# A change to a kernel

A Trainium2 kernel in Tile. Each change is traced through the code before it is run; then its result is given, and at the end why.

## The inputs

From the reference program:

~~~python
D_MODEL = 1024
BATCH = 1
SEQ = 256
DEPTH = 2
N_META = 16
N_A_LAYERS = DEPTH // 2
N_B_LAYERS = DEPTH - N_A_LAYERS
CONV_W = 3
N_HEADS = 8
QK_NOPE_DIM = 128
QK_ROPE_DIM = 64
V_DIM = 128
Q_RANK = 384
KV_RANK = 256
ROPE_THETA = 10000.0
Q_BLOCK = 128
N_GROUPS = 8
EXPERTS_PER_GROUP = 8
N_EXPERTS = N_GROUPS * EXPERTS_PER_GROUP
TOP_K_IN_GROUP = 2
D_EXPERT = 256
EXPERT_BLOCK = 128
NORM_EPS = 1e-6
MIX_WIDTH = 2 * D_MODEL
HEAD_DIM = 128
HGRN_WIDTH = MIX_WIDTH // 2
NSA_WIDTH = MIX_WIDTH - HGRN_WIDTH
HGRN_HEADS = HGRN_WIDTH // HEAD_DIM
NSA_HEADS = NSA_WIDTH // HEAD_DIM
NSA_KV_GROUPS = 2
NSA_HEADS_PER_GROUP = NSA_HEADS // NSA_KV_GROUPS
KV_WIDTH = NSA_KV_GROUPS * HEAD_DIM
N_BRANCHES = 3
HGRN_CHUNK = 64
CMP_BLOCK = 32
CMP_STRIDE = 16
SEL_BLOCK = 64
N_SELECT = 16
WINDOW = 512
ROPE_THETA_2 = 500000.0
ROT_DIM = HEAD_DIM // 4
FORCE_SCORE = 1e4
IN_COLS = sum(IN_SPLITS)
_drawn_inputs = setup_inputs
def setup_inputs(seed=0):
    out = dict(first_inputs(seed))
    for name, value in second_inputs(seed + 1).items():
        if name != "x":
            out[name + "_2"] = value
    return out
def setup_inputs(seed=0):
    import zlib
    import numpy as np
    out = dict(_drawn_inputs(seed))
    spreads = {}
    factors = {'kv_norm_g': 6.676,
     'ckv_norm_g': 6.503,
     'cq_norm_g': 8.0,
     'cmp_pos_k_2': 8.0,
     'cmp_b1_k_2': 64.0,
     'cmp_b1_v_2': 8.0}
    for name, (base, spread) in spreads.items():
        noise = np.random.default_rng([zlib.crc32(name.encode()), seed]).standard_normal(out[name].shape)
        drawn = base * np.exp(spread * noise) if base else spread * noise
        out[name] = __import__('jax').numpy.asarray(drawn.astype(out[name].dtype))
    for name, factor in factors.items():
        out[name] = (out[name] * factor).astype(out[name].dtype)
    return out
~~~

## The kernel

This version passes the check below. Parts that the changes do not touch are left out, as marked.

~~~python
from contextlib import ExitStack, contextmanager
from itertools import chain
import numpy as np
import concourse.bass as bass
import concourse.tile as tile
from concourse import mybir
from concourse.bass import ds
F32 = mybir.dt.float32
BF16 = mybir.dt.bfloat16
F32R = mybir.dt.float32r
I32 = mybir.dt.int32
U32 = mybir.dt.uint32
AF = mybir.ActivationFunctionType
ALU = mybir.AluOpType
AX = mybir.AxisListType
PSUM = bass.MemoryType.PSUM
D = 1024
KT = 8
S = 256
META = 16
T = META + S
TILES = ((0, 16), (16, 128), (144, 128))
NE = 64
FE = 256
CAP = 32
BIG = 512
MAXOV = 16
EPS = 1e-6
NEG = -1e30
WSLOT = KT * T
WBUFS = 20
LEVELS = (64, 32, 16, 8, 4, 2)
SPLITS = (("hq", 1024), ("hf", 1024), ("hi", 1024), ("hz", 1024), ("nq", 1024), ("kc", 256), ("vc", 256),
          ("ks", 256), ("vs", 256), ("kw", 256), ("vw", 256), ("ng", 24), ("nz", 1024))
OFF = {}
_o = 0
for _n, _w in SPLITS:
    OFF[_n] = _o
    _o += _w
def const_arrays():
    f = np.float32
    p = np.arange(128)
    c0, c1, c2 = {}, {}, {}
    c0["ident"] = np.eye(128)
    c0["ones"] = np.ones((128, 128))
    stack = np.zeros((128, CAP))
    stack[p, p % CAP] = 1
    c1["stack"] = stack
    c1["iota1"] = np.tile(np.arange(1, CAP + 1)[None], (128, 1))
    c1["emask"] = (p[:, None] // CAP == np.arange(4)[None])
    c1["pcol1"] = p[:, None] + np.ones((1, 1))
    c1["iota64"] = np.tile(np.arange(64)[None], (128, 1))
    c1["thr"] = np.tile(CAP * np.arange(1, 9)[None], (128, 1))
    ev, cv = np.meshgrid(np.arange(64), np.arange(1, 9), indexing="ij")
    c1["ovbase"] = np.tile((ev * BIG + cv * CAP).reshape(1, -1), (128, 1))
    c1["before"] = (p[:, None] < p[None, :])
    inv = f(10000.0) ** (-np.arange(0, 64, 2, dtype=f) / f(64))
    ang = (np.arange(T, dtype=f)[:, None] * inv[None, :]).astype(f)
    cos, sin = np.cos(ang).T, np.sin(ang).T
    c1["cosa"] = np.concatenate([cos, cos, cos, cos], 0)
    c1["sina"] = np.concatenate([-sin, sin, -sin, sin], 0)
    perm = np.zeros((128, 128))
    sw = (p // 64) * 64 + (p % 64 + 32) % 64
    perm[sw, p] = 1
    c1["perm"] = perm
    tri = np.where(p[None, :] <= p[:, None], 0.0, NEG)
    c1["mask"] = np.concatenate([np.zeros((128, T - 128)), tri], 1)
    stk = np.zeros((128, CAP))
    stk[p, p % CAP] = 1
    c2["stack"] = stk
    c2["mask"] = np.concatenate([np.zeros((128, 128)), tri], 1)
    n = np.arange(16)
    for b in range(2):
        c2[f"cm{b}"] = np.where((n[None, :] < 15) & (16 * n[None, :] + 31 <= p[:, None] + 128 * b), 0.0, NEG)
    c2["cval"] = np.stack([(p >= 31), np.ones(128)], 1)
    half = 16
    inv = f(500000.0) ** (f(-2.0) * np.arange(half, dtype=f) / f(32))
    for nm, pos in (("b", np.arange(S)), ("c", np.minimum(16 * n + 31, S - 1))):
        ang = (pos.astype(f)[:, None] * inv[None, :]).astype(f)
        cos, sin = np.cos(ang).T, np.sin(ang).T
        z = np.zeros((96, len(pos)))
        c2["cos" + nm] = np.concatenate([cos, cos, z + 1], 0)
        c2["sin" + nm] = np.concatenate([-sin, sin, z], 0)
    for L in LEVELS:
        t = p.reshape(-1, 2, L)[:, 1].reshape(1, 64)
# ... lines 86 to 100 left out
class Builder:
# ... lines 102 to 106 left out
    def wload(self, src, kt, cols):
        w = self.wp.tile([128, WSLOT], F32, name="w", tag="w")
# ... lines 109 to 111 left out
    def wload_flat(self, src):
        w = self.wp.tile([128, WSLOT], F32, name="w", tag="w")[:, :KT * 256]
        self.nc.sync.dma_start(out=w, in_=src)
        return w
    def wload_four(self, src):
        w = self.wp.tile([128, WSLOT], F32, name="w", tag="w")[:, :KT * 256]
        self.nc.sync.dma_start(out=w.rearrange("p (e k m) -> p e k m", e=4, k=2), in_=src)
        return w
    def half(self, name, dt=F32):
        if name in self.halves:
            return self.halves.pop(name)
        w = self.wp.tile([128, WSLOT], dt, name=name, tag="w")
        self.halves[name] = w[:, 1024:2048]
        return w[:, :1024]
    def slot(self, name, n=T, dt=F32):
        w = self.wp.tile([128, WSLOT], dt, name=name, tag="w")
        return w[:, :KT * n].rearrange("p (k t) -> p k t", k=KT)
# ... lines 129 to 132 left out
    def take(self):
# ... lines 134 to 136 left out
        self.ahead(self.depth)
        return w
    def make_plan(self):
# ... lines 140 to 145 left out
        def moe(layer, following):
# ... lines 147 to 169 left out
        moe(0, first_mla)
# ... lines 171 to 177 left out
        for half in range(2):
            for g in range(2):
                dense(a["w_o"][0, 512 * half:512 * half + 512], 512 * g, 512)
        moe(1, lambda: [dense(a["w_in_2"][0], OFF["hq"] + c, 256) for c in (0, 256)])
        for l in range(2):
# ... lines 183 to 190 left out
            for half in range(2):
                for g in range(4):
                    s = a["w_out_2"][l, 1024 * half:1024 * half + 1024]
# ... lines 194 to 196 left out
        self.depth = DEPTH['conv']
# ... lines 198 to 213 left out
    def banked(self, name, **tags):
        self.banks = tags
        return self.tc.tile_pool(name=name, bufs=1, space=PSUM)
# ... lines 217 to 245 left out
    def pair(self):
        return [self.wp.tile([128, WSLOT], F32R, name="w" + x, tag="w") for x in "hl"]
# ... lines 248 to 253 left out
    def split_rope(self, w, g):
        pair = [self.half("wk", F32R).rearrange("p (k j c) -> p k j c", k=KT, j=2) for _ in range(2)]
# ... lines 256 to 265 left out
    def split_x(self, name, src, n, g=None, new=None):
        l, h = self.slot(name, n, F32R), self.slot(name + "h", n, F32R)
# ... lines 268 to 333 left out
    def build(self):
        nc, tc, a = self.nc, self.tc, self.a
        with ExitStack() as st:
# ... lines 337 to 339 left out
            self.wp = st.enter_context(tc.tile_pool(name="wp", bufs=WBUFS))
            with ExitStack() as s1:
                self.start(st, s1)
                self.conv()
                self.dump("h1", self.hT)
                if self.stop == "conv":
                    return
                self.moe(0)
                self.dump("h2", self.hT)
                if self.stop == "moe0":
                    return
                self.mla()
                self.dump("h3", self.hT)
                if self.stop == "mla":
                    return
                self.moe(1)
                self.dump("h4", self.hT)
                if self.stop == "moe1":
                    return
            self.block2()
    def load_consts(self, pool, i):
        c = pool.tile([128, self.a[f"const{i}"].shape[1]], F32, name=f"const{i}")
        self.nc.sync.dma_start(out=c, in_=self.a[f"const{i}"])
        self.c.update({k: c[:, o:o + n] for k, (o, n) in self.lays[i].items()})
    def start(self, st, s1):
        nc, tc, a = self.nc, self.tc, self.a
        self.kp = kp = st.enter_context(tc.tile_pool(name="kp", bufs=1))
        self.cp = cp = s1.enter_context(tc.tile_pool(name="c1", bufs=1))
        self.c, self.vec = {}, {}
        self.mark("load")
        self.exp_ln()
        self.hT = self.slot("hT")
        with self.banked("ldp", mm=4) as self.pp:
            xs = []
            for i, (t0, n) in enumerate(TILES):
                x = self.half("x")
                nc.sync.dma_start(out=x[:n], in_=a["meta_tokens"] if i == 0 else a["x"][0, t0 - META:t0 - META + n])
                xs.append(x[:n])
                if i == 0:
                    self.load_consts(kp, 0)
            self.ident, self.ones = self.c["ident"], self.c["ones"]
            self.eps = kp.tile([128, 1], F32, name="eps")
            nc.vector.memset(self.eps, EPS)
            self.three = kp.tile([128, 1], F32, name="three")
            nc.vector.memset(self.three, 1.5)
            self.load_vectors(0, (
                ("mix", a["norm_mix_g"]), ("ffn", a["norm_ffn_g"]), ("conv", a["conv_w"][0, :, 0, :]),
                ("kv", a["kv_norm_g"]), ("fin", a["final_norm_g"]), ("ckv", a["ckv_norm_g"]), ("cq", a["cq_norm_g"])))
            self.ahead(self.depth)
            for k in range(KT):
                p = self.bank()
                for (t0, n), x in zip(TILES, xs):
                    nc.tensor.transpose(p[:, t0:t0 + n], x[:, 128 * k:128 * k + 128], self.ident[:n, :n])
                self.copy(self.hT[:, k], p[:, :T])
    def load_vectors(self, i, table):
        nc = self.nc
        raw = self.cp.tile([128, 128], F32, name="raw", tag="raw")
        cols = self.kp.tile([128, 128], F32, name=f"vec{i}")
        o = 0
        for name, v in table:
            L = v.shape[0] if len(v.shape) == 2 else 1
            n = int(np.prod(v.shape)) // 128
            rows = v.rearrange("(k p) -> k p" if len(v.shape) == 1 else "l (k p) -> (l k) p", p=128)
            nc.sync.dma_start(out=raw[o:o + n], in_=rows)
            for l in range(L):
                self.vec[name + (str(l) if len(v.shape) == 2 else "")] = cols[:, o + l * n // L:o + (l + 1) * n // L]
            o += n
        p = self.bank()
        nc.tensor.transpose(p[:, :o], raw[:o], self.ident[:o, :o])
        self.copy(cols[:, :o], p[:, :o])
    def start_more(self):
        nc, a, cp = self.nc, self.a, self.cp
        self.load_vectors(1, (
            ("pre", a["pre_norm_2"]), ("post", a["post_norm_2"]), ("lb", a["hgrn_lb_logits_2"]),
            ("out", a["hgrn_out_norm_2"]), ("b1k", a["cmp_b1_k_2"]), ("b1v", a["cmp_b1_v_2"])))
        self.gpk = []
        for l in range(2):
            self.gpk.append(cp.tile([128, KT], F32, name=f"gpk{l}"))
            nc.sync.dma_start(out=self.gpk[l], in_=a["norm_ffn_g"][l].rearrange("(p k) -> p k", k=KT))
        self.gg = self.kp.tile([128, KT], F32, name="gg")
        nc.vector.tensor_mul(self.gg, self.vec["fin"], self.vec["pre0"])
        self.lower_bounds(self.kp)
        self.load_consts(cp, 1)
        self.ones16 = cp.tile([128, 128], BF16, name="ones16")
        nc.gpsimd.tensor_copy(self.ones16, self.ones)
        self.before16 = cp.tile([128, 128], BF16, name="before16")
        nc.gpsimd.tensor_copy(self.before16, self.c["before"])
    def only2(self, hT):
        nc, tc = self.nc, self.tc
        with ExitStack() as st:
            self.make_plan()
            self.wp = st.enter_context(tc.tile_pool(name="wp", bufs=WBUFS))
            self.halves = {}
            with ExitStack() as s1:
                self.start(st, s1)
                with self.banked("ldp", mm=4) as self.pp:
                    self.start_more()
            self.ready = []
            self.plan_i = self.taken = 12 + 4 + 192 + 14 + 192
            nc.scalar.dma_start(out=self.hT, in_=hT)
            self.block2()
    def add_h(self, k, ps, t0=0):
        self.nc.vector.tensor_add(self.hT[:, k, t0:], self.hT[:, k, t0:], ps)
    def conv(self):
        nc, tc, a = self.nc, self.tc, self.a
        V = nc.vector
        self.mark("conv")
        with tc.tile_pool(name="cv", bufs=1) as cp, self.banked("cvp", mm=5, lg=1, tp=2) as self.pp:
            new = self.scratch(cp)[1]
            hn = self.split_x("hn", self.hT, T, self.vec["mix0"], new)
            self.presplit(2)
            cw = [self.vec[f"conv{s}"] for s in range(3)]
            r, r2 = [cp.tile([128, T], F32, name=nm) for nm in ("r", "r2")]
            yh, yl = self.slot("yh", T, F32R), self.slot("yl", T, F32R)
            for g in range(4):
                if g == 1:
                    self.start_more()
                cs = cp.tile([128, 2, T], F32, name="cs", bufs=2)
                z = cp.tile([128, 2, T + 2], F32, name="z", bufs=2)
# ... lines 459 to 490 left out
    def router(self, layer, new, lgt, tpt):
        nc, V, a = self.nc, self.nc.vector, self.a
        self.layer = layer
        self.tiles = TILES[layer:]
# ... lines 495 to 497 left out
        rt = self.cp.tile([128, KT, 72], F32, name="rt", tag="rt")
        nc.scalar.dma_start(out=rt[:, :, 0:8], in_=a["w_grp"][layer].rearrange("(k p) e -> p k e", p=128))
        nc.scalar.dma_start(out=rt[:, :, 8:72], in_=a["w_exp"][layer].rearrange("(k p) e -> p k e", p=128))
        with self.in_order(V, after=True):
            V.tensor_tensor(out=rt, in0=rt, in1=g[:, :, None].to_broadcast([128, KT, 72]), op=ALU.mult)
        self.hp = [[self.half("hp0" if n < 128 else "hp", F32R).rearrange("t (k p) -> t k p", k=KT) for _ in "hl"]
                   for _, n in self.tiles]
# ... lines 505 to 525 left out
        lgs = self.cp.tile([72, T], F32, name="lgs", tag="lgs")[:, :nT]
        self.copy(lgs, lg[:72, :nT], "a")
        pl = self.bank(tpt)
        self.L = self.cp.tile([128, 3, 72], F32, name="L", tag="L")
# ... lines 530 to 534 left out
        self.ssum = self.cp.tile([128, 3], F32, name="ssum", tag="ssum")
# ... lines 536 to 563 left out
        def tl(name, shape, dt=F32):
            p = mp if name in ("cm", "code", "counts", "wt", "g5") else rp
            return p.tile(shape, dt, name=name, tag=name)
# ... lines 567 to 574 left out
    def choose(self, mp, tl):
        nc, c = self.nc, self.c
        V = nc.vector
        tiles, b0, nt, nT = self.tiles, self.b0, len(self.tiles), self.nT
# ... lines 579 to 590 left out
        oh = tl("oh", [128, nt, 8])
        i64 = c["iota64"]
        V.tensor_tensor(out=oh, in0=i64[:, None, 0:8].to_broadcast([128, nt, 8]),
                        in1=gf.to_broadcast([128, nt, 8]), op=ALU.is_equal)
        tmp = tl("tmp8", [128, nt, 8, 8])
        V.tensor_tensor(out=tmp, in0=L[:, :, 8:72].rearrange("p i (g e) -> p i e g", g=8),
                        in1=oh[:, :, None, :].to_broadcast([128, nt, 8, 8]), op=ALU.mult)
# ... lines 598 to 630 left out
        tiles, nt, i64 = self.tiles, len(self.tiles), c["iota64"]
# ... lines 632 to 678 left out
    def overflow(self, mp, counts):
        nc, c = self.nc, self.c
        V = nc.vector
        big = self.slot("ovl", 256).rearrange("p k t -> p (k t)")
# ... lines 683 to 707 left out
    def gather(self, sel, nE, tag="pa", eng=None):
        M = CAP * nE
        xg = self.slot("xg", M)
        kb = 2 if nE > 1 else KT
        for k0 in range(0, KT, kb):
            self.gather2(xg, k0, kb, sel, M, tag, eng)
        return xg
    def gather2(self, xg, k0, kb, sel, M, tag, eng):
        p = self.bank(tag)
        for k in range(k0, k0 + kb):
            pairs = [(i, a) for i in range(len(self.tiles)) for a in range(2)]
            for i, a in pairs:
                self.mm(p[:, M * (k - k0):M * (k - k0) + M], self.hp[i][a][:, k], sel[:, i],
                        (i, a) == pairs[0], (i, a) == pairs[-1])
        for k in range(k0, k0 + kb):
            self.copy(xg[:, k], p[:, M * (k - k0):M * (k - k0) + M], eng, self.gpk[self.layer][:, k:k + 1])
    def enter(self, sel, take):
        xg, ws, pg = self.slot("xg", 8 * CAP), take(), self.bank("pg")
        for i in range(KT // 2 + 1):
            if i < KT // 2:
                self.gather2(xg, 2 * i, 2, sel, 8 * CAP, "pa", "a")
            for k in range(2):
                for e in range(4 if i else 0):
                    r = CAP * e
                    self.mm(pg[r:r + CAP, :256], xg[:, 2 * i - 2 + k, r:r + CAP], ws[i - 1][:, 512 * e + 256 * k:512 * e + 256 * k + 256],
                            i == 1 and k == 0, i == KT // 2 and k == 1)
        return xg, pg
    def gate_up(self, mp, xg, o, rcol, take, nE, pg=None):
        nc = self.nc
        M = CAP * nE
        first = int(pg is not None)
        pg = pg if first else self.bank("pg")
        for j in range(first, 2):
            ws = take()
            for k in range(KT):
                for e in range(nE):
                    r = CAP * e
                    self.mm(pg[r:r + CAP, 256 * j:256 * j + 256], xg[:, k, o + r:o + r + CAP], ws[e][:, 256 * k:256 * k + 256],
                            k == 0, k == KT - 1)
        sg = mp.tile([128, 256], F32, name="sg", tag="sg", bufs=2)
        nc.scalar.activation(out=sg[:M], in_=pg[:M, :256], func=AF.Silu, scale=rcol[:M])
        nc.vector.tensor_tensor(out=sg[:M], in0=sg[:M], in1=pg[:M, 256:], op=ALU.mult)
        return sg
    def down(self, mp, sg, selT, gcol, take, nE, by_expert=False):
        nc = self.nc
        M = CAP * nE
        pt = self.bank("pt")
        for c in range(2):
            nc.tensor.transpose(pt[:, M * c:M * c + M], sg[:M, 128 * c:128 * c + 128], self.ident[:M, :M])
        st = mp.tile([128, 2, 128], F32, name="st", tag="st", bufs=2)
        self.copy(st[:, :, :M], pt[:, :2 * M].rearrange("p (c m) -> p c m", c=2), "v")
        pd = [self.bank("pd") for _ in range(2)]
        ws = take()
        order = [(h, c, e) for h in range(2) for c in range(2) for e in range(nE)]
        if by_expert:
            order.sort(key=lambda x: x[2])
        for h, c, e in order:
            self.mm(pd[h][CAP * e:CAP * e + CAP], st[:, c, CAP * e:CAP * e + CAP], ws[e][:, c, 512 * h:512 * h + 512],
                    c == 0, c == 1)
        oh, ol = [self.half("o" if nE > 1 else "o1", F32R) for _ in "hl"]
        for h in range(2):
            d = slice(512 * h, 512 * h + 512)
            nc.scalar.activation(out=oh[:M, d], in_=pd[h][:M], func=AF.Identity, scale=gcol[:M])
            nc.vector.scalar_tensor_tensor(ol[:M, d], pd[h][:M], gcol[:M], oh[:M, d].bitcast(F32), op0=ALU.mult, op1=ALU.subtract)
        for k in range(KT):
            p = self.bank("pc")
            for a, o in enumerate((oh, ol)):
                self.mm(p[:, :self.nT], o[:M, 128 * k:128 * k + 128], selT, a == 0, a == 1)
            self.add_h(k, p[:, :self.nT], self.b0)
    def moe(self, layer):
        self.mark(f"route{layer}")
        self.depth = DEPTH["moe"] + layer
        self.ahead(self.depth)
        nc, tc, c = self.nc, self.tc, self.c
        V = nc.vector
        with tc.tile_pool(name="mo", bufs=1) as mp:
            NQ = NE // 4
            four = lambda: [self.take() for _ in range(4)]
            with ExitStack() as st:
                with tc.tile_pool(name="rt", bufs=1) as rp:
                    with self.banked("mop", mm=6, idle=1) as self.pp:
                        sel, weigh = self.route(mp, rp)
                    self.mark(f"experts{layer}")
                    self.pp = st.enter_context(self.banked("moq", pa=2, pg=1, pt=1, pd=2, pc=2))
                    self.depth = DEPTH["experts"]
                    with self.in_order(nc.tensor, after=True):
                        xg, pg = self.enter(sel, four)
                    with self.in_order(V, after=True):
                        code, counts = weigh()
                mq = st.enter_context(tc.tile_pool(name="me", bufs=1))
                with self.in_order(nc.scalar, V, after=True):
                    to = self.slots4(mq, sel, 0)
                for q in range(NQ):
                    last = q == NQ - 1
                    if last:
                        self.depth = DEPTH["over"]
                    with self.in_order(nc.scalar, V, after=True):
                        if q % 2 and not last:
                            sel = self.select(mp, (q + 1) // 2)
                        if not last:
                            nto = self.slots4(mq, sel, q + 1)
                        sg = self.gate_up(mq, xg, 128 * (q % 2), to[2], four, 4, None if q else pg)
                        if last:
                            self.exp_ln()
                        if q % 2 and not last:
                            xg = self.gather(sel, 8)
                        self.down(mq, sg, *to[:2], four, 4, last)
                        to = nto
                    if q == NQ - EARLY - 1:
                        self.presplit(2)
                    if q == 1:
                        over = self.overflow(mq, counts)
                    if q == NQ // 2 - 2:
                        self.depth = DEPTH["mid"]
                    if q == NQ // 2 - 1:
                        self.mark(f"over{layer}")
                        self.overflown(mq, layer, code, over)
                        self.depth = DEPTH["experts"]
                        self.mark(f"experts{layer}b")
    def to_slots(self, mp, sel, m, weigh, cols):
        nc, n = self.nc, self.nT
        p = self.bank("pt")
        for i, (t0, nt) in enumerate(self.tiles):
            o = t0 - self.b0
            nc.tensor.transpose(p[:m, o:o + nt], sel[:nt, i].bitcast(F32), self.ident[:nt, :nt])
        weigh(p[:m, T:T + cols])
        s = mp.tile([128, n], F32R, name="selT", bufs=2)
        self.copy(s[:m], p[:m, :n], "a")
        return s[:m], p[:m, T:T + cols]
    def slots4(self, mp, sel, q):
        V = self.nc.vector
        sel = sel[:, :, 128 * (q % 2):128 * (q % 2) + 128]
        def weigh(out):
            for i, (t0, n) in enumerate(self.tiles):
                self.mm(out, sel[:n, i].bitcast(F32), self.g5[:n, i, q], i == 0, i == len(self.tiles) - 1)
        s, w = self.to_slots(mp, sel, 128, weigh, 5)
        g = mp.tile([128, 6], F32, name="gcol", bufs=3)
        V.scalar_tensor_tensor(g[:, 2:6], w[:, 0:4], 1.0, self.c["emask"], op0=ALU.mult, op1=ALU.mult, accum_out=g[:, 0:1])
        V.tensor_copy(g[:, 1:2], w[:, 4:5])
        return s, g[:, 0:1], g[:, 1:2]
    def overflown(self, mp, layer, code, over):
        nc, tc, c = self.nc, self.tc, self.c
        V = nc.vector
        cnt, ovb, ove = over
        nt = len(self.tiles)
        n = nc.values_load(cnt[0:1, 0:1], min_val=0, max_val=MAXOV)
        with tc.For_i(0, n, 1) as it:
            e = nc.sync.value_load(ove[0:1, ds(it, 1)], min_val=0, max_val=NE - 1)
            base = mp.tile([128, 1], F32, name="base")
            V.tensor_copy(base, ovb[:, ds(it, 1)])
            sel = mp.tile([128, nt, CAP], F32R, name="selo")
            V.tensor_tensor(out=sel, in0=self.cm[:, :, 0:CAP], in1=self.cm[:, :, 0:CAP], op=ALU.not_equal)
            parts = [mp.tile([128, nt, CAP], F32, name=f"selo{j}") for j in (1, 2)]
            for i, (t0, m) in enumerate(self.tiles):
                for j, s in enumerate(parts):
                    V.tensor_scalar(s[:m, i], c["iota1"][:m], base[:m], code[:m, i, j:j + 1],
                                    op0=ALU.add, op1=ALU.is_equal)
                V.tensor_add(sel[:m, i], parts[0][:m, i], parts[1][:m, i])
            a = self.a
            names = iter(("w_gate", "w_up"))
            gu = lambda: [self.wload_flat(a[next(names)][layer, ds(e, 1)].rearrange("o (p k) m -> p (o k m)", p=128))]
            dn = lambda: [self.wload(a["w_down"][layer, ds(e, 1)].rearrange("o f d -> (o f) d"), 2, D)]
            def weigh(out):
                for i, (t0, m) in enumerate(self.tiles):
                    for j, s in enumerate(parts):
                        self.mm(out[:, 0:1], s[:m, i], self.wt[:m, i, j:j + 1], i == j == 0, i == nt - 1 and j == 1)
                for i, (t0, m) in enumerate(self.tiles):
                    self.mm(out[:, 1:2], sel[:m, i].bitcast(F32), self.wt[:m, i, 2:3], i == 0, i == nt - 1)
            selT, w = self.to_slots(mp, sel, CAP, weigh, 2)
            g = mp.tile([128, 2], F32, name="gcolo")
            V.tensor_copy(g[:CAP], w)
            sg = self.gate_up(mp, self.gather(sel, 1), 0, g[:, 1:2], gu, 1)
            self.down(mp, sg, selT, g[:, 0:1], dn, 1)
    def mla(self):
        nc, tc, c = self.nc, self.tc, self.c
        V = nc.vector
        self.mark("mla")
        self.depth = DEPTH["mla"]
        self.nscr = (1, 6)
        with tc.tile_pool(name="ml", bufs=1) as mp, self.banked("mlp", mm=2, A=3, T=2, O=1) as self.pp:
            new = self.scratch(mp)[1]
            with self.in_order(nc.scalar):
                hs = self.split_x("hs", self.hT, T)
                hterms = self.sumsq(new, self.hT, T)
            self.presplit(2)
            row = lambda nm: mp.tile([128, T], F32, name=nm)
            r, r2 = row("r"), row("r2")
            c128 = lambda m: slice(128 * m, 128 * m + 128)
            def latent(name, hl, K, cols, t0=0):
                h, l = hl[:, 0], hl[:, 1]
                n = T - t0
                terms, m = [], 0
                for cc in cols:
                    w = self.take_split()
                    for j in range(cc):
                        p = self.bank()
                        self.dense(p[:, :n], w, hs, c128(j), slice(t0, T))
                        self.split(p[:, :n], h[:, m], l[:, m])
                        sq = new("sq", [128, n])
                        nc.scalar.activation(out=sq, in_=p[:, :n], func=AF.Square)
                        terms.append(sq)
# ... lines 909 to 917 left out
            two = lambda name, K, n=T: self.slot(name, n, F32R)[:, :2 * K].rearrange("p (i k) t -> p i k t", i=2)
# ... lines 919 to 927 left out
            kn = self.slot("kn")
            v = [mp.tile([16, D], F32, name="v0")] + [self.half("v") for _ in range(2)]
            qn = self.slot("qn", S)
            qr = mp.tile([128, 4, S], F32, name="qr")
            oT = self.slot("oT", S, F32R)
            oh = self.slot("oh", S, F32R)
# ... lines 934 to 958 left out
            def wo(half):
                for c in range(2):
                    w = self.take_split()
                    for j in range(4):
                        p = self.bank()
                        self.dense(p[:, :S], w, [t[:, 4 * half:4 * half + 4] for t in (oh, oT)], c128(j))
# ... lines 965 to 994 left out
            def pv(h, sA, sB):
# ... lines 996 to 1000 left out
                nc.scalar.activation(out=oh[:, h], in_=po[:, :S], func=AF.Copy)
                V.tensor_tensor(out=oT[:, h], in0=po[:, :S], in1=oh[:, h].bitcast(F32), op=ALU.subtract)
            for g in (ukv(0), uq(0)):
                for _ in g:
# ... lines 1005 to 1007 left out
            step = lambda n: [next(fill, None) for _ in range(n)]
# ... lines 1009 to 1024 left out
            for _ in fill:
# ... lines 1026 to 1028 left out
            for _ in wo(1):
# ... lines 1030 to 1052 left out
    def act_tile(self, name):
        return self.slot(name, S)
# ... lines 1055 to 1072 left out
    def block2(self):
        nc, tc, a = self.nc, self.tc, self.a
        with ExitStack() as st:
            cp = self.bp = st.enter_context(tc.tile_pool(name="c2", bufs=1))
            self.load_consts(cp, 2)
# ... lines 1078 to 1080 left out
    def lower_bounds(self, cp):
        nc, V = self.nc, self.nc.vector
        t = lambda n: cp.tile([128, KT], F32, name=n)
# ... lines 1084 to 1107 left out
    def layer2(self, l):
        nc, tc, a, c = self.nc, self.tc, self.a, self.c
        V = nc.vector
        self.depth = DEPTH["b2"]
        with tc.tile_pool(name="b2", bufs=1) as mp, self.banked("b2p", mm=2, A=3, T=2, O=1) as self.pp:
# ... lines 1113 to 1133 left out
            else:
                x2 = self.x2
                xg, yg, yf, r = self.parted
                with self.in_order(nc.scalar):
                    self.presplit(1)
                    xl, xh = self.slot("xn", S, F32R), self.slot("xnh", S, F32R)
# ... lines 1140 to 1187 left out
            def run(*gens):
                for g in gens:
                    for _ in g:
                        pass
            def weave(main, fill, n=1):
                for _ in main:
                    for _ in range(n):
# ... lines 1195 to 1201 left out
            oh = self.act_tile("oh")
# ... lines 1203 to 1214 left out
            weave(self.hgrn(mp, 0, lf, kk, q, hi, oh, gout), fill)
# ... lines 1216 to 1222 left out
            kv4 = self.slot("kv4", 256)
# ... lines 1224 to 1252 left out
            def gates():
                with self.in_order(nc.scalar, V, after=True):
                    w = self.split(wng, *[mp.tile([128, KT, 24], F32R, name="wng" + x) for x in "hl"])
# ... lines 1256 to 1282 left out
            weave(self.hgrn(mp, 1, lf, kk, q, hi, oh, gout), fill)
# ... lines 1284 to 1290 left out
            def gate_h():
                zsh, zsl = self.slot("zsh", S, F32R), self.slot("zsl", S, F32R)
# ... lines 1293 to 1295 left out
                for k in range(KT):
                    V.tensor_mul(zh[:, k], zh[:, k], oh[:, k])
# ... lines 1298 to 1313 left out
            znh, znl = self.slot("znh", S, F32R), self.slot("znl", S, F32R)
# ... lines 1315 to 1332 left out
            grow = self.half("grow")
# ... lines 1334 to 1358 left out
                for b in range(2):
                    o = xt[:, b, 512 * h:512 * h + 512]
                    V.scalar_tensor_tensor(o, yt[:, b, 512 * h:512 * h + 512], r[:, b:b + 1], o, op0=ALU.mult, op1=ALU.add)
                    nc.sync.dma_start(out=self.out[128 * b:128 * b + 128, 512 * h:512 * h + 512], in_=o)
    def rope_b(self, mp, x, cos, sin, n, m):
        V = self.nc.vector
        t = self.scratch(mp)[0]("ropeb", [32, n, m])
        V.stream_shuffle(out=t, in_=x, mask=[(i + 16) % 32 for i in range(32)])
        V.tensor_tensor(out=t, in0=t, in1=sin, op=ALU.mult)
        V.tensor_tensor(out=x, in0=x, in1=cos, op=ALU.mult)
        V.tensor_add(x, x, t)
    def compress(self, mp, kv, cw):
        nc, V = self.nc, self.nc.vector
        pos, b1, w2 = cw
        p = self.bank()
        nc.tensor.transpose(p[:, :32], pos, self.ident[:32, :32])
        posT = mp.tile([128, 32], F32, name="posT", tag="posT", bufs=2)
        self.copy(posT, p[:, :32])
        F = self.half("F").rearrange("p (l g n) -> p l g n", l=32, g=2)
        V.memset(F[:, :, :, 15:], 0.0)
        for g in range(2):
            for h in range(2):
                win = kv[:, g, 16 * h:16 * h + 240].rearrange("p (n l) -> p l n", l=16)
                ls = slice(16 * h, 16 * h + 16)
                V.tensor_tensor(out=F[:, ls, g, :15], in0=win, in1=posT[:, ls, None].to_broadcast([128, 16, 15]), op=ALU.add)
        yield
        w1 = (self.take(), self.take())
        self.presplit(2)
        pp = self.bank()
        for l in range(32):
            j = l % 4
            self.mm(pp[32 * j:32 * j + 32, :128], F[:, l].rearrange("p g n -> p (g n)"), w1[l // 16][:, l % 16], l < 4, l >= 28)
        yield
        part = mp.tile([128, 128], F32, name="cpart", tag="cpart", bufs=2)
        self.copy(part, pp[:, :128])
        ps = self.bank()
        self.mm(ps[:, :32], part, self.c["stack"], True, True)
        nb = mp.tile([128, 1], F32, name="nb1", tag="nb1", bufs=2)
        V.tensor_scalar(nb, b1, -1.0, None, op0=ALU.mult)
        e = mp.tile([128, 32], F32, name="ce", tag="ce", bufs=2)
        nc.scalar.activation(out=e, in_=ps[:, :32], func=AF.Exp, scale=-1.0, bias=nb)
        V.tensor_scalar(e, e, 1.0, None, op0=ALU.add)
        V.reciprocal(out=e, in_=e)
        V.scalar_tensor_tensor(e, ps[:, :32], b1, e, op0=ALU.add, op1=ALU.mult)
        self.cmp_out = e
        yield
    def hgrn(self, mp, g, lf, kk, q, hi, z, gout):
        nc, V, c = self.nc, self.nc.vector, self.c
        tl = lambda n, sh, **k: mp.tile(sh, F32, name=n, tag=n, **k)
        hs = slice(4 * g, 4 * g + 4)
        kg, qg, lg = kk[:, hs], q[:, hs], lf[:, hs]
        b = lg.rearrange("p h t -> p (h t)")
        for h in range(4):
            V.tensor_tensor_scan(out=lg[:, h], data0=c["reset"], data1=lg[:, h], initial=0.0, op0=ALU.mult, op1=ALU.add)
        AT = self.wp.tile([128, WSLOT], F32, name="AT", tag="w")[:, :1536].rearrange("p (i h t) -> p i h t", i=3, h=4)
        blocks = lambda x: [x[:, :, 128:256], x[:, :, 0:128]]
        fl = lambda x: x.rearrange("p h t -> p (h t)")
        K0, K1 = [self.half("qk").rearrange("p (h t) -> p h t", h=4) for _ in range(2)]
        nc.scalar.activation(out=fl(K0), in_=fl(kg), func=AF.Exp, scale=-1.0)
        V.tensor_tensor(out=fl(kg), in0=fl(kg), in1=b, op=ALU.add)
        k1, b1 = fl(K1), b.rearrange("p (n u) -> p n u", u=2)
        V.tensor_tensor(out=k1[:, 0::2], in0=b1[:, :, 1], in1=fl(kg)[:, 0::2], op=ALU.subtract)
        nc.scalar.activation(out=k1[:, 0::2], in_=k1[:, 0::2], func=AF.Exp)
        nc.scalar.activation(out=k1[:, 1::2], in_=fl(K0)[:, 1::2], func=AF.Copy)
        for i, (ke, ko, qq) in enumerate(zip(blocks(K0), blocks(K1), blocks(qg))):
            p = self.bank("A")
            for h in range(4):
                for u, k in enumerate((ke, ko)):
                    self.mm(p[:, 128 * h + 64 * u:128 * h + 64 * u + 64], k[:, h], qq[:, h, u::2], True, True)
            V.tensor_tensor(out=AT[:, i], in0=p.rearrange("p (h u n) -> p h n u", h=4, u=2),
                            in1=c["lm1"].rearrange("p (n u) -> p n u", u=2)[:, None].to_broadcast([128, 4, 64, 2]), op=ALU.mult)
        def scale(L):
            E = self.half("qk")
            if L == 128:
                b4, c4, E4 = [x.rearrange("p (h c t) -> p h c t", h=4, c=4) for x in (b, fl(kg), E)]
                r01 = tl("r01", [128, 4, 1])
                V.tensor_add(r01, b4[:, :, 0, 63:64], b4[:, :, 1, 63:64])
                bc = lambda x: x.to_broadcast([128, 4, 64])
                V.tensor_tensor(out=E4[:, :, 0], in0=bc(r01), in1=c4[:, :, 0], op=ALU.subtract)
                V.tensor_tensor(out=E4[:, :, 1], in0=bc(b4[:, :, 1, 63:64]), in1=c4[:, :, 1], op=ALU.subtract)
                V.tensor_copy(E4[:, :, 2], b4[:, :, 2])
                V.tensor_tensor(out=E4[:, :, 3], in0=bc(b4[:, :, 2, 63:64]), in1=b4[:, :, 3], op=ALU.add)
            else:
                bl, cl, El = [x.rearrange("p (n u l) -> p n u l", u=2, l=L) for x in (b, fl(kg), E)]
                ref = bl[:, :, 0, L - 1:L].to_broadcast([128, 2 * S // L, L])
                V.tensor_tensor(out=El[:, :, 0], in0=ref, in1=cl[:, :, 0], op=ALU.subtract)
                if L == 64:
                    V.tensor_copy(El[:, :, 1], bl[:, :, 1])
                else:
                    V.tensor_tensor(out=El[:, :, 1], in0=bl[:, :, 1], in1=ref, op=ALU.subtract)
            nc.scalar.activation(out=E, in_=E, func=AF.Exp)
            v = lambda x: x.rearrange("p (n u l) -> p n u l", u=2, l=L)
            V.tensor_tensor(out=v(E)[:, :, 1], in0=v(fl(qg))[:, :, 1], in1=v(E)[:, :, 1], op=ALU.mult)
            return E.rearrange("p (h t) -> p h t", h=4)
        levels = (128,) + LEVELS
        nxt = scale(128)
        yield
        for L, L2 in zip(levels, levels[1:] + (None,)):
            QK, nxt = nxt, L2 and scale(L2)
            p = self.bank("A")
            if L == 128:
                for h in range(4):
                    self.mm(p[:, 128 * h:128 * h + 128], QK[:, h, 0:128], QK[:, h, 128:256], True, True)
                self.copy(AT[:, 2], p.rearrange("p (h t) -> p h t", h=4))
            else:
                for i, x in enumerate(blocks(QK)):
                    for h in range(4):
                        o = 256 * i + 64 * h
                        self.mm(p[:, o:o + 64], x[:, h], x[:, h].rearrange("p (n u l) -> p n u l", u=2, l=L)[:, :, 1], True, True)
                lm = c[f"lm{L}"].bitcast(I32).rearrange("p (n l) -> p n l", l=L)[:, None]
                V.copy_predicated(out=AT[:, 0:2].rearrange("p i h (n u l) -> p (i h) n u l", u=2, l=L)[:, :, :, 1],
                                  mask=lm.to_broadcast([128, 8, 64 // L, L]), data=p.rearrange("p (a n l) -> p a n l", a=8, l=L))
            yield
        for hp in range(2):
            po = self.bank("T")
            for j in range(2):
# ... lines 1475 to 1477 left out
                self.mm(o.rearrange("p (a t) -> p a t", a=2), hi[:, 0, vv], AT[:, 1:3, h], True, False)
                self.mm(o[:, 128:], hi[:, 1, vv], AT[:, 0, h], False, True)
# ... lines 1480 to 1494 left out
        tl = lambda n, sh, **k: mp.tile(sh, F32, name=n, tag=n, **k)
# ... lines 1496 to 1508 left out
                P = []
                for br, (s, m, n) in enumerate(((s1[:, :16], c[f"cm{b}"], 16), (s1[:, 16:16 + nk], mk, nk),
                                                (s2[:, :nk], mk, nk))):
                    t = tl(f"nt{br}{b}", [128, n], bufs=2) if br == 0 else small("nt", [128, n])
                    V.tensor_tensor_reduce(out=t, in0=s, in1=m, scale=-sc, scalar=3e38, op0=ALU.add, op1=ALU.min,
                                           accum_out=mx[:, b, br:br + 1])
                    nc.scalar.activation(out=t, in_=t, func=AF.Exp, scale=-1.0, bias=mx[:, b, br:br + 1],
                                         accum_out=sm[:, b, br:br + 1])
                    P.append(t)
                out.append(P)
            V.tensor_scalar(sm, sm, 1e-30, None, op0=ALU.max)
            V.reciprocal(out=sm, in_=sm)
            V.tensor_mul(sm, sm, ga[:, :, 3 * h:3 * h + 3])
            for b in range(2):
                for br in range(3):
                    self.copy(out[b][br], out[b][br], "v" if br == 2 else "a", sm[:, b, br:br + 1])
            return out
        def attend(h, Ps):
            g = h // 4
            pS, pW = self.bank("T"), self.bank("T")
            for b, P in enumerate(Ps):
                nc.tensor.transpose((pS, pW)[b][:16, 384:512], P[0], self.ident)
                for br, pt in ((1, pS), (2, pW)):
                    for j in range(b + 1):
                        nc.tensor.transpose(pt[:, 128 * b + 128 * j:128 * b + 128 * j + 128],
                                            P[br][:, 128 * j:128 * j + 128], self.ident)
            tc_, tS, tW = small("ntc", [16, S]), big("ntS", [128, 384]), big("ntW", [128, 384])
            self.copy(tS, pS[:, :384], "a")
            self.copy(tW, pW[:, :384], "a")
            for b, pt in enumerate((pS, pW)):
                self.copy(tc_[:, 128 * b:128 * b + 128], pt[:16, 384:512], "a")
            return tc_, tS, tW
        def pv(h, tc_, tS, tW):
            g = h // 4
            po = self.bank("O")
            vg = slice(128 * g, 128 * g + 128)
            self.mm(po[:, :S], vcmp[:, g], tc_, True, False)
            for v, t, last in ((vs, tS, False), (vw, tW, True)):
                self.mm(po[:, :S], v[:, 0, vg], t[:, :S], False, False)
                self.mm(po[:, 128:S], v[:, 1, vg], t[:, S:], False, last)
            self.copy(on[:, h], po[:, :S])
        pr = scores(0)
        yield
        for h in range(8):
            nxt = scores(h + 1) if h < 7 else None
            yield
            t = attend(h, pr)
            yield
            pv(h, *t)
            pr = nxt
ORDER2 = (("hq", 0, 512), ("hf", 0, 512), ("hf", 512, 512), ("hq", 512, 512), ("hi", 0, 1024), ("kc", 0, 256), ("vc", 0, 256),
# ... lines 1560 to 1566 stand in the diff
       'ckv_norm_g', 'w_ukv', 'w_dq', 'cq_norm_g', 'w_uq', 'w_o', 'w_grp', 'w_exp', 'w_gate', 'w_up', 'w_down',
       'final_norm_g', 'pre_norm_2', 'post_norm_2', 'w_in_2', 'hgrn_lb_logits_2', 'hgrn_out_norm_2',
       'cmp_pos_k_2', 'cmp_w1_k_2', 'cmp_b1_k_2', 'cmp_w2_k_2', 'cmp_pos_v_2', 'cmp_w1_v_2', 'cmp_b1_v_2',
       'cmp_w2_v_2', 'w_out_2']
def kernel(**inputs):
    import concourse.bacc as _bacc
    import concourse.tile as _tile
    from concourse.bass_utils import run_bass_kernel_spmd as _run
    tables = const_arrays()
    host = {n: np.ascontiguousarray(inputs[n]) for n in INS}
    host.update({f"const{i}": t for i, (t, _) in enumerate(tables)})
    nc = _bacc.Bacc("TRN2", target_bir_lowering=False, num_devices=1)
    arrays, aps = {}, {}
    for n, v in host.items():
        arrays[f"in_{n}_dram"] = v
        aps[n] = nc.dram_tensor(f"in_{n}_dram", v.shape, mybir.dt.from_np(v.dtype), kind="ExternalInput").ap()
    out = nc.dram_tensor("out_0_dram", (S, D), F32, kind="ExternalOutput").ap()
    with _tile.TileContext(nc) as tc:
        Builder(tc, aps, out, [lay for _, lay in tables]).build()
    r = _run(nc, [arrays], core_ids=[0])
    return np.asarray(r.results[0]["out_0_dram"]).reshape(1, S, D)
~~~

## The check

Each version is built for the chip and then run in the instruction-level simulator with its race detector on. The run must end, and the outputs must be finite and agree with the reference within bounds. A version can fail by a data race, a semaphore race, a deadlock, NaN or inf, wrong values, a read of memory that it has not written, or a refusal by the build. The simulator fills memory that was never written with NaN and refuses most reads of bytes that still belong to an earlier tile. Tile gives a tile its slot at its first write; tiles of one tag take their slots in the order in which the code first writes them, while other ready work may be reordered; a deadlock over slots is found when the kernel is built.

## Change 1, to the kernel above

~~~diff
--- before.py
+++ after.py
@@ -1560,7 +1560,7 @@
           ("ks", 0, 256), ("cmpk", 0, 0), ("kw", 0, 256), ("vs", 0, 256), ("cmpv", 0, 0), ("vw", 0, 256),
           ("nq", 0, 1024), ("hz", 0, 1024), ("nz", 0, 1024))
 EARLY = 2
-DEPTH = {"conv": 5, "over": 7, "moe": 15, "experts": 8, "mid": 10, "mla": 3, "b2": 2}
+DEPTH = {"conv": 5, "over": 7, "moe": 15, "experts": 8, "mid": 11, "mla": 3, "b2": 2}
 MANUAL = False
 MARKS = None
 INS = ['x', 'meta_tokens', 'norm_mix_g', 'norm_ffn_g', 'conv_w_in', 'conv_w', 'conv_w_out', 'kv_norm_g', 'w_dkv',
~~~

### Trace

1. The diff has one hunk. It alters `DEPTH["mid"]` from 10 to 11. The constant sets how many planned weight tiles stay loaded ahead, all in tag `"w"` of pool `wp` (`WBUFS = 20` slots of `WSLOT` = 8·272 = 2176 floats, 8704 bytes). No shape, PSUM bank, index, engine or explicit semaphore changes.

2. Where is the value used? `if q == NQ // 2 - 2: self.depth = DEPTH["mid"]` runs with NQ = 16 at the end of q = 6. The value is read by `self.ahead(self.depth)` in each `take()` of q = 7. After `overflown`, `self.depth = DEPTH["experts"]` restores 8. So only the twelve takes of q = 7 (gate 4, up 4, down 4) see 11, once in each MoE layer. The body of `ahead` is left out; it is taken to bring the unconsumed loads up to the depth.

3. Persistent holders of tag `"w"` in layer 0: `hT` takes 1. `self.hp` takes two halves named `"hp0"` (1 slot) and four named `"hp"` (2 slots), so 3. The current `xg` (8·256 = 2048 floats) takes 1. That is 5. Layer 1 drops the 16-row tile and has 4. The entry of the MoE is a cross-check: `DEPTH["moe"] + layer` gives 15 ahead + 1 + 3 + `xg` = 20, and 16 + 1 + 2 + 1 = 20 in layer 1, which is exactly the pool.

4. First trips of q = 7, gate. Ready is 8 on entry. Take one pops one and refills to 11: 12 weight tiles. Takes two to four give 13, 14, 15. With the 5 holders that is 20, and layer 1 reaches 19. The `"o"` slot of q = 6 and its four down weights are released by matmuls earlier in the code, so a load that meets them waits only for finished or runnable work.

5. Would one unseen holder, for instance `"ovl"` if `overflow` keeps a view of it, make a cycle? The count would be 21 at the fourth take. The load that has no slot is the farthest one ahead. The gate matmuls read `ws[e]`, four tiles loaded long before, and `xg`; none needs the stalled load. They finish, four slots return, and the load proceeds. A stalled look-ahead therefore delays but does not close a cycle here.

6. Middle trips, up: the gate tiles are released by the preceding matmul loop, so 4 + 11 + 5 = 20 again. Then `xg = self.gather(sel, 8)` allocates a second `xg`. Its slot comes from up tiles or the old `xg`, both last read by matmuls before it. Those matmuls write `pg`, whose previous reader is the earlier `sg` computation; nothing waits on the new `xg`.

7. Last trips, down: 4 + 11 + `hT` + 3 + new `xg` = 20. Then `oh, ol` ask for one slot. Their first write reads `pd[h][:M]`, which follows the down matmuls that release weight tiles. Outstanding then: 11 + 5 + 1 = 17.

8. The overflow loop: 16 slots are held across it (11 ready, 5 holders), leaving 4 where there were 5. One iteration writes `xg`, gate, up, down and `"o1"` (two halves, one slot): five tiles for four slots. Is that a cycle? The first four fit. `"o1"` is first written from `pd`, after gate, up and the small `xg` have all been read, so at least one of their slots is back. Even two free slots would do, since up can follow gate. With an empty loop (n = 0) nothing in the body runs; its tiles are written and read inside it.

9. Can a held load be read wrongly, or out of order? The plan order and `take()` order are unchanged; only the issue point moves one item earlier. Slot reuse and DMA completion waits come from the framework's dependency tracking. The source weights are kernel inputs that the printed code does not write, so an earlier read sees the same data.

10. After the loop, depth 8 with ready 11: the first three takes of q = 8 issue no load, and the fourth returns ready to 8. The later `presplit(2)` at q = 13 and `DEPTH["over"]` see the old state.

11. SBUF bytes are unchanged, because `WBUFS` is unchanged. No new operand or access appears.

12. Weighing: the riskiest place is the overflow body with four slots for five tiles, closed by `"o1"` being written from `pd` only after the gate and up matmuls. The 20-slot peak is closed by matmuls independent of the look-ahead. The forecast is a pass, with the unseen `ahead` the remaining doubt.

Verdict before the run: it passes the check (chance of passing: 90 in 100).

### Result

The version deadlocked.

~~~text
DeadlockException: Deadlock detected!
Tile xg_3320 (needed by I-3267, BassTileLoopBlock from kernel.py::854) is waiting for a slot of tag 'w' of pool 'wp' (bufs=20); only 16 of that tag's slots are held (by hT_65, hp0_1089, hp_1090, hp_1091, w_3043, w_3045, w_3047, w_3081, w_3083, w_3085, w_3087, w_3192, w_3194, w_3196, w_3198, xg_3124), but this control-flow block can't start until as many are free as its body uses.
If the tiles on a line above must be live at the same time, raise bufs= for their tag or give some of them another tag.
  line 1584, in kernel: with _tile.TileContext(nc) as tc:
~~~

## Trying a fix

Step 8 reached this place, counting 16 held and five body tiles for the four left of `bufs=20`, but let body tiles reuse slots. The message forbids that: the loop block needing `xg_3320` cannot start until all it uses are free. A repair must shrink that need to four.

~~~diff
--- before.py
+++ after.py
@@ -706,7 +706,7 @@
         V.tensor_copy(ove, p[0:1, MAXOV:2 * MAXOV])
         return cnt, ovb, ove
-    def gather(self, sel, nE, tag="pa", eng=None):
+    def gather(self, sel, nE, tag="pa", eng=None, xg=None):
         M = CAP * nE
-        xg = self.slot("xg", M)
+        xg = self.slot("xg", M) if xg is None else xg
         kb = 2 if nE > 1 else KT
         for k0 in range(0, KT, kb):
@@ -877,5 +877,6 @@
             g = mp.tile([128, 2], F32, name="gcolo")
             V.tensor_copy(g[:CAP], w)
-            sg = self.gate_up(mp, self.gather(sel, 1), 0, g[:, 1:2], gu, 1)
+            xg = mp.tile([128, KT, CAP], F32, name="xgo", tag="sg", bufs=2)
+            sg = self.gate_up(mp, self.gather(sel, 1, xg=xg), 0, g[:, 1:2], gu, 1)
             self.down(mp, sg, selT, g[:, 0:1], dn, 1)
     def mla(self):
~~~

The small gathered tile leaves tag `"w"`, so the body uses gate, up, down and `"o1"`: four slots, exactly those free. It is 8·32 = 256 floats, the size of an `"sg"` slot, so SBUF does not grow. The new risk is that the body now uses both `"sg"` slots; the earlier `sg` tiles are released by transposes before the loop, and the next one follows in code order. A pass is likely, with depth 11 kept. Chance of passing: 88 in 100.

The patched version passed the check.

The run confirms that a body with one tile fewer in tag `"w"` fits at `"mid": 11`; the patched version was not run on a chip. This cures the fault for the check and keeps the whole change. It gives up a spare slot: the body now uses both of tag `"sg"`, so the loop waits until the earlier `sg` tiles are released. The run does not show how tight the other tags are. Shrinking the body's need is not the only repair, although the try says "must": one held slot fewer or one slot more in `bufs` meets the same count, the latter only if SBUF has room.

## Why change 1 failed

The rule comes from the message: a control-flow block needs all the slots its body uses, beyond those its tiles already hold, free before it starts. What the eleven weights loaded ahead serve stands after the loop, and so does the last reader of the `xg` gathered in q = 7; all of it follows a new `"pg"` tile, and tiles of that tag are first written in code order, the loop's before that of q = 8, so none of their slots comes back first. In layer 0, which the held `hp0_1089` names, 10 ahead leave 15 slots held and five free, an exact fit.

On a chip. The build stops while the instructions are being ordered, so no program exists and nothing reaches a chip.

The trace in hindsight. Step 8 had the deciding numbers, then closed them with "`"o1"` is first written from `pd`", assuming that tiles inside the loop can take over each other's slots once the block has started. It never asked what the block needs before it starts. It even claimed that "two free slots would do". Its remark on an empty loop gives no safety either: `n` is known only at run time, and the block's slots must be free when the kernel is built.

The printed code offered a sign: the depth is set at the end of q = 6, one q before `self.overflown(mq, layer, code, over)`, and reset just after that call, which ties the value to the loop.

Step 5's argument, that a stalled load only delays, does not carry over from straight-line tiles to the block, and step 12 repeats step 8's closure. The five holders of step 3 and the 16 held slots of step 8 agree with the message; it does not show step 4's peak. The patched version keeps the depth and passes with one body tile moved out of the tag, which bears out the count.

To carry over. When a change raises the number of tiles held across a `For_i`, subtract the held slots from `bufs` and compare the rest with every slot that the body uses of that tag beyond those already held, without counting reuse inside the body.
